# A change to a kernel

A Trainium2 kernel in raw Bass. Each change is traced through the code before it is run; then its result is given, and at the end why.

## The inputs

From the reference program:

~~~python
D_MODEL = 1024
BATCH = 1
SEQ = 512
DEPTH = 2
SSD_D_INNER = D_MODEL
SSD_HEADDIM = 64
SSD_HEADS = SSD_D_INNER // SSD_HEADDIM
SSD_GROUPS = 2
SSD_STATE = 128
SSD_CONV = 5
SSD_CHUNK = 128
MLSTM_D = D_MODEL
MLSTM_HEADS = 8
MLSTM_HEADDIM = MLSTM_D // MLSTM_HEADS
MLSTM_CHUNK = 128
GLA_HEADS = 4
GLA_DK = D_MODEL // 2
GLA_DV = D_MODEL
GLA_HEAD_DK = GLA_DK // GLA_HEADS
GLA_HEAD_DV = GLA_DV // GLA_HEADS
GLA_RANK = 16
GLA_TAU = 16.0
GLA_CHUNK = 64
FFN_DIM = 11 * D_MODEL // 4
FFN_CONV = 3
NORM_EPS = 1e-6
SSD_XBC = SSD_D_INNER + 2 * SSD_GROUPS * SSD_STATE
L0_SPLITS = (SSD_D_INNER, SSD_XBC, 2 * SSD_HEADS, MLSTM_D, MLSTM_D, MLSTM_D, MLSTM_D, 4 * MLSTM_HEADS)
L0_IN = sum(L0_SPLITS)
L0_MIX = SSD_D_INNER + MLSTM_D
L1_SPLITS = (GLA_DK, GLA_DK, GLA_DV, GLA_DV, 2 * GLA_RANK)
L1_IN = sum(L1_SPLITS)
N_EVEN_LAYERS = (DEPTH + 1) // 2
N_ODD_LAYERS = DEPTH // 2
DEPTH_2 = 1
N_HEADS_A = 8
N_KV_HEADS_A = 2
HEAD_DIM_A = 64
IDX_HEADS = 8
IDX_DIM = 64
def setup_inputs(seed=0):
    out = dict(first_inputs(seed))
    for name, value in second_inputs(seed + 1).items():
        if name != "x":
            out[name + "_2"] = value
    return out
def setup_inputs(seed=0):
    import zlib
    import numpy as np
    out = dict(_drawn_inputs(seed))
    spreads = {}
    factors = {'ab_ig_bias': 4.478,
     'g_mix_2': 3.355,
     'b_gate_2': 8.0,
     'g_qa_2': 7.997,
     'g_ka_2': 8.0,
     'g_idx_k_2': 6.44,
     'conv_b_2': 21.535,
     'ln_g_2': 13.498,
     'ln_b_2': 35.763,
     'g_mem_2': 8.0,
     'g_qm_2': 8.0,
     'g_km_2': 8.0,
     'b_rg_2': 64.0,
     'b_re_2': 54.226,
     'g_ffn_2': 5.93}
    for name, (base, spread) in spreads.items():
        noise = np.random.default_rng([zlib.crc32(name.encode()), seed]).standard_normal(out[name].shape)
        drawn = base * np.exp(spread * noise) if base else spread * noise
        out[name] = jnp.asarray(drawn.astype(out[name].dtype))
    for name, factor in factors.items():
        out[name] = (out[name] * factor).astype(out[name].dtype)
    return out
~~~

## The kernel

This version passes the check below. Parts that the changes do not touch are left out, as marked.

~~~python
from contextlib import ExitStack
import numpy as np
import concourse.bass as bass
from concourse import mybir
F32 = mybir.dt.float32
F32R = mybir.dt.float32r
U32 = mybir.dt.uint32
I32 = mybir.dt.int32
ALU = mybir.AluOpType
ACT = mybir.ActivationFunctionType
AX = mybir.AxisListType
P = 128
T = 512
NT = T // P
D = 1024
KD = D // P
BANK = 512
# ... lines 18 to 33 left out
GLA_H, GLA_DK, GLA_DV, GLA_RANK, GLA_TAU, GLA_L = 4, 128, 256, 16, 16.0, 64
# ... lines 35 to 44 left out
NE, EPG, NG, EF = 32, 8, 4, 256
# ... lines 46 to 57 left out
        self.sem, self.base = sem, 0
# ... lines 59 to 72 left out
    k.nc, k.A = nc, A
    seen = {}
    def sb(name, shape, dt=F32, to=ctx):
        seen[name] = seen.get(name, 0) + 1
        name = name if seen[name] == 1 else f"{name}_{seen[name]}"
        return to.enter_context(nc.sbuf_tensor(name, shape, dt))
    def signal(name):
        return Signal(ctx.enter_context(nc.semaphore(name)))
    k.new_count = signal
    k.ps = ctx.enter_context(nc.psum_tensor("ps", [P, NBANKS, BANK], F32))
# ... lines 83 to 85 left out
    k.ident = sb("ident", [P, P])
# ... lines 87 to 95 left out
    k.up_loaded = [signal("up_loaded0"), signal("up_loaded1")]
# ... lines 97 to 108 left out
    k.x_ready = signal("x_ready")
    k.w_hi_ready, k.w_lo_ready, k.h_hi_ready, k.h_lo_ready, k.products = (
        signal(name) for name in ("w_hi_ready", "w_lo_ready", "h_hi_ready", "h_lo_ready", "products"))
# ... lines 112 to 120 left out
    k.sb = signal("step_sb")
# ... lines 122 to 124 left out
def load_weights(k, sp, w, width=None):
    s = sum(k.asked) % 2
    tiles, cols = w.shape[0] // P, w.shape[1]
# ... lines 128 to 136 left out
def setup(k, first, xn, extra, extra_loaded):
    nc, A = k.nc, k.A
    rows = k.h[:, :, :].rearrange("p a b -> p (a b)")[:, 0:7 * P].rearrange("p (g c) -> p g c", g=7)
# ... lines 140 to 224 left out
def norm_rows(k, dve, src, xn, tiles, loaded=None):
# ... lines 226 to 242 left out
def norm_to_cm(k, src, gain, dst, xn, tiles=NT, rows_done=False, loaded=None):
# ... lines 244 to 278 left out
def rest(engine, lo, whole, hi):
    return engine.tensor_tensor(lo, whole, hi.bitcast(F32), ALU.subtract)
def product(nc, out, left, right, start, stop, **more):
    nc.tensor.matmul(out, left[0], right[0], start=start, stop=False, **more)
    nc.tensor.matmul(out, left[0], right[1], start=False, stop=False, **more)
    return nc.tensor.matmul(out, left[1], right[0], start=False, stop=stop, **more)
PIECES = 3
PER_CM = KD // 2
def project(k, jobs, src=None, tiles=NT, after=(), cold=False, vector=None, scalar=None, load=None, split=True, depth=PIECES, held=None, fresh=True, fill=0):
# ... lines 288 to 295 left out
    for j, (w, layout, _) in enumerate(jobs):
        first, cols = len(accs), w.shape[1]
# ... lines 298 to 334 left out
    def part(buffer, p):
        j, rows, cols = pieces[p]
        t, n = rows.stop - rows.start, cols.stop - cols.start
        return buffer[:, p % depth, 0:t * n].rearrange("p (t n) -> p t n", t=t)
    with ExitStack() as own:
# ... lines 340 to 357 left out
        def _(pe):
            fill_wait(k, NBANKS - 1, 2)
            ready, turned = 0, 0 if fresh else KD
            for j, n, rows, p in groups:
# ... lines 362 to 370 left out
                for c in rows:
# ... lines 372 to 379 left out
                    if c >= turned:
                        turned = c + 1
# ... lines 382 to 449 left out
def project_out(k, lhs, tiles, w, gain, next_gain, after=(), scratch=None, x_back=None):
# ... lines 451 to 474 left out
    with ExitStack() as own:
# ... lines 476 to 494 left out
        def _(pe):
            def tile(n, t):
                for half in range(2):
                    last = product(nc, k.ps[:, 2 * t + half, :], [h[:, n % ROWS_HELD, t * P:(t + 1) * P] for h in (l_hi, l_lo)],
                                   [h[:, n % ROWS_HELD, half * BANK:(half + 1) * BANK] for h in (w_hi, w_lo)], n == 0, n == tiles - 1,
                                   skip_group_check=True)
# ... lines 501 to 509 left out
            def turned(t):
# ... lines 511 to 527 left out
        def _(act):
# ... lines 529 to 539 left out
            def result(t):
                if gain is not None:
                    act.wait_ge(*k.products(bulk + t + 1))
                    root_of(t, whole(t), ss, root, k.root_ready)
# ... lines 544 to 551 left out
        def _(dve):
# ... lines 553 to 560 left out
            def result(t):
                if gain is None:
                    dve.wait_ge(*k.products(bulk + t + 1))
                    nc.vector.tensor_tensor(k.x[:, t, :], k.x[:, t, :], whole(t), ALU.add).then_inc(k.x_ready.sem, 1)
                    return
                dve.wait_ge(*k.root_ready(t + 1))
                nc.vector.reciprocal(ss[:, t:t + 1], root[:, t:t + 1])
                dve.drain()
                nc.vector.scalar_tensor_tensor(out=scratch[:, t, :], in0=whole(t), scalar=ss[:, t:t + 1], in1=k.gpost[:, :],
                                               op0=ALU.mult, op1=ALU.mult)
                dve.drain()
                nc.vector.tensor_tensor(k.x[:, t, :], k.x[:, t, :], scratch[:, t, :], ALU.add).then_inc(k.x_ready.sem, 1)
# ... lines 573 to 584 left out
    for signal in (k.w_hi_ready, k.w_lo_ready, k.h_hi_ready, k.h_lo_ready):
        signal.close(tiles)
    k.products.close(bulk + NT)
    for signal in (k.x_ready, k.mean_ready, k.turned_read):
        signal.close(NT)
    for signal in (k.norm_ready, k.acc_ready):
# ... lines 591 to 684 left out
class Stream:
# ... lines 686 to 689 left out
        self.after, self.done = [], []
# ... lines 691 to 731 left out
    def rest(self, dve, p):
        k = self.k
        dve.wait_ge(*k.w_hi_ready(p + 1))
        rest(k.nc.vector, self.part(1, p), self.raw(p), self.part(0, p)).then_inc(k.w_lo_ready.sem, 1)
# ... lines 736 to 781 left out
def front(k, g, keep, b):
# ... lines 783 to 836 left out
    with nc.Block(no_gpsimd_drain=True) as block:
# ... lines 838 to 863 left out
        def _(pe):
# ... lines 865 to 895 left out
            def scores():
                pe.wait_ge(*conv_ready(XT))
                pe.wait_ge(*x_read(4))
                for grp in range(2):
                    for c in range(NT):
                        last = nc.tensor.matmul(k.ps[:, 6 + grp, chunk(c)], b.bc[:, grp, chunk(c)], b.bc[:, 2 + grp, chunk(c)], start=True, stop=True,
                                                skip_group_check=True)
# ... lines 903 to 922 left out
            def mixed(n):
# ... lines 924 to 930 left out
                for j in range(4):
                    at = slice((hg * 4 + j) * SSD_P, (hg * 4 + j + 1) * SSD_P)
                    last = nc.tensor.matmul(k.ps[:, 6, at], b.wt[:, n % 2, chunk(j)], b.xdt[:, 2 * grp + d, at], start=(n % 4 == 0 and j == 0), stop=(n % 4 == 3),
                                            skip_group_check=True)
                last.then_inc(y_done.sem, 1)
            def carried(q, which):
# ... lines 937 to 939 left out
                before = sum(len(ways(m // 2)) for m in range(q)) + which
# ... lines 941 to 1072 left out
        def _(dve):
# ... lines 1074 to 1194 left out
            def carried(q, which):
# ... lines 1196 to 1198 left out
                before = sum(len(ways(m // 2)) for m in range(q)) + which
# ... lines 1200 to 1229 left out
            rest(nc.vector, b.dtg_w[1][:, :, :], b.dtg_raw[:, :, :], b.dtg_w[0][:, :, :]).then_inc(dtg_lo.sem, 1)
# ... lines 1231 to 1294 left out
def mlstm_gates(k, g, r):
# ... lines 1296 to 1302 left out
    with nc.Block(no_gpsimd_drain=True) as block:
# ... lines 1304 to 1337 left out
        def _(dve):
# ... lines 1339 to 1371 left out
            nc.vector.tensor_tensor(r.diag[:, :].rearrange("h (n q) -> h n q", n=H), spread(so[:, :, :, :].rearrange("h s d c -> h (s d c)").rearrange("h (o q) -> h o q", o=1), [H, H, 4 * NT]),
                                    spread(k.ident[0:H, 0:H].rearrange("h (n o) -> h n o", o=1), [H, H, 4 * NT]), ALU.mult).then_inc(k.vc.sem, 1)
# ... lines 1374 to 1399 left out
def mlstm_states(k, r, k_cm, v, cst, kw, o, o_dram):
# ... lines 1401 to 1409 left out
    with nc.Block(no_gpsimd_drain=True) as block:
# ... lines 1411 to 1440 left out
        def _(act):
            act.wait_ge(*k.da(1))
            nc.scalar.copy(r.nm_rows[0:H, :, :], r.nm[:, :, :]).then_inc(k.sa.sem, 1)
            act.wait_ge(*k.da(2))
            nc.scalar.copy(r.si_rows[0:H, :, :], r.si[:, :, :]).then_inc(k.sa.sem, 1)
# ... lines 1446 to 1497 left out
def mlstm_mix(k, g, r, q_cm, k_cm, v, cst, hm, o, sq, ms, b, first_out):
# ... lines 1499 to 1501 left out
    NUM, S, SI, ARG = 0, 3, (4, 7), 5
# ... lines 1503 to 1509 left out
    with nc.Block(no_gpsimd_drain=True) as block:
# ... lines 1511 to 1514 left out
        def _(pe):
# ... lines 1516 to 1521 left out
            def rows(n):
# ... lines 1523 to 1678 left out
    nc, A, sb = k.nc, k.A, k.alloc
# ... lines 1680 to 1779 left out
def load_up(k, sp, w, s, at):
    wt = w.rearrange("(t p) n -> p t n", p=P)
    for half in range(2):
        sp.dma_start(up_slot(k, s)[:, :, half, :], wt[:, :, bass.ds(at + half * FFN, P)]).then_inc(k.up_loaded[s].sem, 16)
# ... lines 1784 to 1790 left out
def ffn(k, layer, gain, next_gain, after):
# ... lines 1792 to 1812 left out
    def wait(engine, signal, i, per, more):
        sem, base = signal(0)
        engine.wait_ge(sem, i * per + (base + more))
# ... lines 1816 to 1820 left out
    def down_parts(n):
        at = [0, 4 * D, 7 * D, 10 * D, 13 * D][n % ROWS_HELD]
        rows, left = area[:, at:at + 2 * D], area[:, at + 2 * D:at + 3 * D]
# ... lines 1824 to 1835 left out
    with ExitStack() as own:
# ... lines 1837 to 1860 left out
        def _(pe):
# ... lines 1862 to 1872 left out
            def tile(n, t):
                rows, left = down_parts(n)
# ... lines 1875 to 1878 left out
            def turned(t):
# ... lines 1880 to 1918 left out
        def _(act):
            def split(i, s):
                wait(act, k.up_loaded[s], i, 32, 32)
                for half in range(2):
                    nc.scalar.copy(up_part(0, s, half), up_slot(k, s)[:, :, half, :]).then_inc(k.w_hi_ready.sem, 1)
# ... lines 1924 to 1935 left out
            def split_down(n):
                if n % 4 == 0:
                    act.wait_ge(k.loaded[landed[n // 4][0]].sem, landed[n // 4][1])
                act.wait_ge(*k.products(FT - 1 if n == 0 else FT if n < ROWS_HELD else FT + n - ROWS_HELD + 1))
                act.wait_ge(*k.vb(2 + n + 1))
                rows, left = down_parts(n)
                nc.scalar.copy(rows[0], down_raw(n)).then_inc(k.w_hi_ready.sem, 1)
                nc.scalar.copy(left[0], g_cm[:, n, :]).then_inc(k.h_hi_ready.sem, 1)
# ... lines 1944 to 1947 left out
            def result(t):
                act.wait_ge(*k.products(FT + bulk + t + 1))
                root_of(t, whole(t), ss, root, k.root_ready)
            def norm(t):
                act.wait_ge(*k.x_ready(t + 1))
                root_of(t, k.x[:, t, :], ss2, root2, k.mean_ready)
            def read_out(t):
                act.wait_ge(*k.acc_ready(2 * t + 1))
                nc.scalar.copy(*turned_half(t, 0)).then_inc(k.turned_read.sem, 1)
            split(0, 0)
            for c in range(KD):
                nc.scalar.copy(h_hi[:, c, :], k.h[:, c, :]).then_inc(k.h_hi_ready.sem, 1)
# ... lines 1960 to 1969 left out
        def _(dve):
            def remainders(i, s):
                for half in range(2):
                    wait(dve, k.w_hi_ready, i, 4, 2 * s + half + 1)
                    rest(nc.vector, up_part(1, s, half), up_slot(k, s)[:, :, half, :], up_part(0, s, half)).then_inc(k.w_lo_ready.sem, 1)
            def down_remainders(n):
                rows, left = down_parts(n)
                dve.wait_ge(*k.w_hi_ready(2 * FT + n + 1))
                rest(nc.vector, rows[1], down_raw(n), rows[0]).then_inc(k.w_lo_ready.sem, 1)
                dve.wait_ge(*k.h_hi_ready(KD + n + 1))
                rest(nc.vector, left[1], g_cm[:, n, :], left[0]).then_inc(k.h_lo_ready.sem, 1)
# ... lines 1981 to 2000 left out
            def result(t):
                dve.wait_ge(*k.root_ready(t + 1))
                nc.vector.reciprocal(ss[:, t:t + 1], root[:, t:t + 1])
                dve.drain()
                nc.vector.scalar_tensor_tensor(out=scratch[:, t, :], in0=whole(t), scalar=ss[:, t:t + 1], in1=k.gpost[:, :],
                                               op0=ALU.mult, op1=ALU.mult)
                dve.drain()
                nc.vector.tensor_tensor(k.x[:, t, :], k.x[:, t, :], scratch[:, t, :], ALU.add).then_inc(k.x_ready.sem, 1)
# ... lines 2009 to 2021 left out
            for c in range(KD):
                dve.wait_ge(*k.h_hi_ready(c + 1))
                rest(nc.vector, h_lo[:, c, :], k.h[:, c, :], h_hi[:, c, :]).then_inc(k.h_lo_ready.sem, 1)
# ... lines 2025 to 2034 left out
    for signal in (k.sa, k.sb, k.va):
# ... lines 2036 to 2043 left out
    for signal in (k.root_ready, k.x_ready, k.mean_ready, k.turned_read):
        signal.close(NT)
    for signal in (k.norm_ready, k.acc_ready):
# ... lines 2047 to 2062 left out
def gla_stream(k, jobs, b):
    nc = k.nc
    H, W = GLA_H, GLA_DV
    S = 1.0 / GLA_TAU
# ... lines 2067 to 2097 left out
    with nc.Block(no_gpsimd_drain=True) as block:
# ... lines 2099 to 2134 left out
        def _(pe):
# ... lines 2136 to 2145 left out
            def decay(i):
# ... lines 2147 to 2152 left out
                rows = slice(32 * d, 32 * d + GLA_RANK)
                nc.tensor.matmul(k.ps[:, 4 + i % 2, :], b.w2[rows, h * P:(h + 1) * P], b.glr[rows, :], start=True, stop=True).then_inc(decayed.sem, 1)
            def turn(u):
# ... lines 2156 to 2163 left out
                last.then_inc(turned.sem, 1)
            def scores(h):
# ... lines 2166 to 2170 left out
                for d in range(2):
                    for t in range(NT):
                        last = nc.tensor.matmul(k.ps[:, 4 + d, tok(t)], b.kd[:, tile(d, h), tok(t)], b.q_in[:, tile(d, h), tok(t)], start=True, stop=True,
                                                skip_group_check=True)
                    last.then_inc(scored.sem, 1)
            def states(g):
# ... lines 2177 to 2180 left out
                for h, d, c, _ in moves(g):
                    rows = slice((c % 2) * GLA_L, (c % 2 + 1) * GLA_L)
# ... lines 2183 to 2247 left out
        def _(act):
            def evacuate(a):
# ... lines 2250 to 2253 left out
                if j < 2:
                    nc.scalar.copy(b.v[:, t, j * BANK:(j + 1) * BANK], st.bank(a)).then_inc(k.acc_free.sem, 1)
                else:
                    nc.scalar.activation(b.r[:, a - 16, :], st.bank(a), ACT.Silu).then_inc(k.acc_free.sem, 1)
# ... lines 2258 to 2267 left out
            nc.scalar.copy(b.glr_w[0], k.glr_raw[:, :, :]).then_inc(glr_hi.sem, 1)
            for c in range(KD):
                nc.scalar.copy(b.h_hi[:, c, :], k.h[:, c, :]).then_inc(k.h_hi_ready.sem, 1)
                if c in (2, 5):
                    st.cast(act, c // 3, 1)
            for p in range(NP + 1):
                if p + LA < NP:
                    st.cast(act, p + LA, 1)
                if p == 0:
                    act.wait_ge(*k.products(1))
                    nc.scalar.copy(b.glr[:, :], k.ps[0:GLR_W, 7, :]).then_inc(glr_ready.sem, 1)
# ... lines 2279 to 2307 left out
                if p in TURNS:
                    u = TURNS[p]
                    d, h = order[u]
                    act.wait_ge(*turned(u + 1))
                    nc.scalar.copy(b.kw[:, u, :], k.ps[:, 4 + u % 2, :]).then_inc(kwt_ready.sem, 1)
# ... lines 2313 to 2320 left out
        def _(dve):
# ... lines 2322 to 2387 left out
            rest(nc.vector, b.glr_w[1], k.glr_raw[:, :, :], b.glr_w[0]).then_inc(glr_lo.sem, 1)
            for c in range(KD):
                dve.wait_ge(*k.h_hi_ready(c + 1))
                rest(nc.vector, b.h_lo[:, c, :], k.h[:, c, :], b.h_hi[:, c, :]).then_inc(k.h_lo_ready.sem, 1)
# ... lines 2392 to 2438 left out
    nc, A, sb = k.nc, k.A, k.alloc
# ... lines 2440 to 2470 left out
def attends(k, causal, memory, s, pt):
    nc = k.nc
    A, M = causal, memory
# ... lines 2474 to 2477 left out
    first = {(kind.heads, t): min(n for n, u in enumerate(units) if u[0] is kind and u[1] == t) for kind in (A, M) for t in range(NT)}
# ... lines 2479 to 2481 left out
    A.at, M.at = 0, NT * A.heads
    A.bank, M.bank = lambda t: AV + t % 2, lambda t: MV
# ... lines 2484 to 2491 left out
    with nc.Block(no_gpsimd_drain=True) as block:
        @block.tensor
        def _(pe):
# ... lines 2495 to 2499 left out
            def turned(n):
# ... lines 2501 to 2572 left out
        def _(act):
            def out(n):
                kind, t, h = units[n]
                if kind is A:
# ... lines 2577 to 2579 left out
                    nc.scalar.copy(pt[:, n % 2, 0:kind.keys_of(t)], k.ps[:, TB + n % 2, 0:kind.keys_of(t)]).then_inc(k.sb.sem, 1)
# ... lines 2581 to 2626 left out
    half = HD // 2
# ... lines 2628 to 2673 left out
def turn_heads(k, rot, cm, index, padded, km, km_cm):
    nc = k.nc
    alone = [(PAIR_K + 2 * g + side, NQ + g, side) for g in range(NKV) for side in range(2)] + [(INDEX + PAIR_KI + side, QK_HEADS + NIDX, side) for side in range(2)]
    def turned(c):
# ... lines 2678 to 2680 left out
    tiles = PAIRS + MH
    with nc.Block(no_gpsimd_drain=True) as block:
# ... lines 2683 to 2688 left out
        def _(dve):
# ... lines 2690 to 2692 left out
            for c in range(1, tiles, 2):
                dve.wait_ge(*k.pa(c + 1))
                nc.vector.tensor_copy(*turned(c)).then_inc(k.vb.sem, 1)
# ... lines 2696 to 2718 left out
        def _(act):
            for c in range(0, tiles, 2):
                act.wait_ge(*k.pa(c + 1))
                nc.scalar.copy(*turned(c)).then_inc(k.sa.sem, 1)
# ... lines 2723 to 2773 left out
    tiles = range(1, NT)
    for step in range(TOPK // 8):
# ... lines 2776 to 2852 left out
def merge(k, branches, weights, gates, tmp, after, held):
# ... lines 2854 to 2868 left out
    with ExitStack() as own:
# ... lines 2870 to 2905 left out
        def _(dve):
            def remainders(p):
# ... lines 2908 to 2910 left out
                rest(nc.vector, w_lo[:, p % PIECES, :], raw(p), w_hi[:, p % PIECES, :]).then_inc(k.w_lo_ready.sem, 1)
# ... lines 2912 to 2933 left out
        def _(act):
            for p, (b, c) in enumerate(pieces):
# ... lines 2936 to 2940 left out
                nc.scalar.copy(w_hi[:, p % PIECES, :], raw(p)).then_inc(k.w_hi_ready.sem, 1)
# ... lines 2942 to 2958 left out
def mixers2(k, next_gain, after):
    nc, A, sb = k.nc, k.A, k.alloc
# ... lines 2961 to 2966 left out
    with ExitStack() as c:
# ... lines 2968 to 3059 left out
        turned = scratch[:, 0:NT, :]
# ... lines 3061 to 3083 left out
def route(k, wr, r, rows, rows_dram, prefetch):
# ... lines 3085 to 3089 left out
    with nc.Block(no_gpsimd_drain=True) as block:
        @block.sync
        def _(sp):
            sp.dma_start(rows_dram.rearrange("(t p) d -> p t d", p=P), rows).then_inc(k.param_loaded.sem, 16)
# ... lines 3094 to 3103 left out
        def _(pe):
            pe.wait_ge(*k.weights_loaded(32))
            for t in range(NT):
                for c in range(KD):
                    last = nc.tensor.matmul(k.ps[:, 0, t * n:(t + 1) * n], k.h[:, c, t * P:(t + 1) * P], wr[:, c, :], start=(c == 0), stop=(c == KD - 1),
                                            skip_group_check=True)
            last.then_inc(k.pa.sem, 1)
        @block.vector
        def _(dve):
            def first(out, values, top, w, fall):
# ... lines 3114 to 3165 left out
            nc.scalar.activation(ex[:, :, 0:NG], ex[:, :, 0:NG], ACT.Exp).then_inc(k.sa.sem, 1)
            act.wait_ge(*k.va(2))
            nc.scalar.activation(m2[:, :, :], m2[:, :, :], ACT.Exp).then_inc(k.sa.sem, 1)
    k.ga.close(1)
    k.pa.close(1)
    k.va.close(2)
    k.sa.close(2)
    k.param_loaded.close(16)
    k.weights_loaded.close(32)
SLOTS = 2 * T
ROWS = 96
# ... lines 3177 to 3182 stand in the diff
        @block.sync
        def _(sp):
            sp.wait_ge(*k.sa(1))
            sp.dma_start(y_dram[NE * ROWS:, :].rearrange("(s p) d -> p s d", p=ROWS),
                         zeros[0:ROWS, :].rearrange("p (o d) -> p o d", o=1).to_broadcast([ROWS, NB - NE, D])).then_inc(y_zeroed, 16)
        @block.tensor
        def _(pe):
            ps = k.ps[:, 0, :]
            for t in range(NT):
                for before in range(t):
                    nc.tensor.matmul(ps[:, t * NE:(t + 1) * NE], k.ones[:, :], r.both[:, before, :], start=(before == 0), stop=False, skip_group_check=True)
                nc.tensor.matmul(ps[:, t * NE:(t + 1) * NE], k.tri[0][:, :], r.both[:, t, :], start=(t == 0), stop=True, skip_group_check=True)
            for t in range(NT):
                nc.tensor.matmul(ps[:, NT * NE:(NT + 1) * NE], k.ones[:, :], r.both[:, t, :], start=(t == 0), stop=(t == NT - 1), skip_group_check=True)
            nc.tensor.matmul(ps[:, (NT + 1) * NE:(NT + 1) * NE + 1], k.tri[0][:, :], k.ones[:, 0:1], start=True, stop=True,
                             skip_group_check=True).then_inc(k.pa.sem, 1)
            pe.wait_ge(*k.va(1))
            for n in range(2 * NT):
                last = nc.tensor.matmul(k.ps[0:ROWS, 1, 0:NB], r.is_slot[:, n, :], r.is_block[:, n, :], start=(n == 0), stop=(n == 2 * NT - 1))
            last.then_inc(k.pb.sem, 1)
        @block.vector
        def _(dve):
            nc.vector.memset(zeros[:, :], 0.0).then_inc(k.sa.sem, 1)
# ... lines 3206 to 3270 left out
            nc.vector.tensor_scalar(r.before_last[:, :], r.count[:, :], -1.0, None, ALU.add)
            nc.vector.tensor_scalar(r.expert[:, :], r.expert_f[:, :, 0], float(NE - 1), None, ALU.min)
            dve.wait_ge(*k.pb(1))
            nc.vector.tensor_copy(r.token[0:ROWS, :], k.ps[0:ROWS, 1, 0:NB])
    k.pa.close(1)
    k.va.close(1)
    k.pb.close(1)
    k.sa.close(1)
def at_block(n, times=1, more=0):
    if isinstance(n, tuple):
        return n[0] * (2 * times) + (n[1] * times + more)
# ... lines 3282 to 3296 stand in the diff
        step(0)
        step(1)
        with engine.Fori(1, NB // 2 - 1) as i:
            with engine.If(i <= before):
                step((i, 0, NB))
                step((i, 1, NB))
        step((before, 2, 4))
        step((before, 3, 4))
    def later(n, d):
# ... lines 3306 to 3311 stand in the diff
            def expert_of(n):
# ... lines 3313 to 3320 stand in the diff
                return isinstance(n, tuple) and n[1] >= 2 and n[2] == 4
            def store(n):
                sp.wait_ge(e.y_ready, at_block(n, 1, 1))
# ... lines 3324 to 3342 stand in the diff
        def _(pool):
            def step(n):
                s = side(n)
                if not early(n, 2):
                    pool.wait_ge(e.turned, at_block(n, 1, -1))
                nc.gpsimd.tensor_copy(e.slot_token[0:ROWS, s:s + 1], r.token[0:ROWS, bass.ds(at_block(n), 1)] if isinstance(n, tuple) else r.token[0:ROWS, n:n + 1])
                pool.drain()
                nc.gpsimd.indirect_dma_start(e.rows[0:ROWS, s, :], None, rows_dram, bass.IndirectOffsetOnAxis(ap=e.slot_token[0:ROWS, s:s + 1], axis=0))\
                    .then_inc(e.gathered[s], 16)
            each_block(pool, pair_before_last(nc.gpsimd), step)
            pool.drain()
        @block.tensor
        def _(pe):
            def turn_rows(n):
                s = side(n)
                pe.wait_ge(e.gathered[s], pair(n, 16))
# ... lines 3359 to 3377 stand in the diff
                pe.wait_ge(e.hid_split, at_block(n, 1, 1))
                if not early(n, 1):
                    pe.wait_ge(e.y_ready, at_block(n))
                for half in range(2):
                    for j in range(FTE):
                        last = product(nc, k.ps[0:ROWS, YB + half, :], [h[:, s, j * ROWS:(j + 1) * ROWS] for h in (e.hid_hi, e.hid_lo)],
                                       [w[:, s, j, half * BANK:(half + 1) * BANK] for w in (e.dn_hi, e.dn_lo)], j == 0, j == FTE - 1)
                last.then_inc(e.down_done, 1)
            def step(n):
                if inside(n, 1):
                    first(later(n, 1))
# ... lines 3389 to 3407 stand in the diff
                if not early(n, 2):
# ... lines 3409 to 3479 stand in the diff
    tiles = out.rearrange("o (t p) d -> p (o t) d", p=P)
    with nc.Block(no_gpsimd_drain=True) as block:
        @block.gpsimd
        def _(pool):
            for n in range(2 * NT):
                at = (n % 2) * NT + n // 2
                nc.gpsimd.indirect_dma_start(picked[:, n, :], None, y_dram, bass.IndirectOffsetOnAxis(ap=r.row[:, at:at + 1], axis=0))\
                    .then_inc(r.row_picked[n], 16)
            for n in range(2 * NT):
                pool.wait_ge(r.row_picked[n], 16)
            pool.drain()
# ... lines 3491 to 3513 left out
def moe(k, out):
    nc, A, sb = k.nc, k.A, k.alloc
    with ExitStack() as c:
# ... lines 3517 to 3519 left out
        r.lg, r.ex, r.oneg, r.m1, r.m2, r.one1, r.one2, r.tmp, r.both = (
            sb("moe_" + name, [P, NT, w], to=c) for name, w in (("logits", NG + NE), ("ex", NG), ("group", NG), ("share1", 1), ("share2", 1),
                                                                ("one1", NE), ("one2", NE), ("tmp", 2), ("both", NE)))
# ... lines 3523 to 3525 left out
        r.blocks, r.end, r.start = (sb("moe_" + name, [P, NE], to=c) for name in ("blocks", "block_end", "block_start"))
# ... lines 3527 to 3530 left out
        r.total = sb("moe_total", [P, 1], to=c)
        r.row = sb("moe_row", [P, 2 * NT], I32, to=c)
        r.token_id = sb("moe_token_id", [P, NT], to=c)
        r.is_slot = sb("moe_is_slot", [P, 2 * NT, ROWS], to=c)
        r.is_block = sb("moe_is_block", [P, 2 * NT, NB], to=c)
        r.ended = sb("moe_ended", [P, NB, NE], to=c)
        r.expert_f = sb("moe_expert_f", [P, NB, 1], to=c)
        r.expert = sb("moe_expert", [P, NB], I32, to=c)
        r.pairs = sb("moe_pairs", [P, NB // 2], to=c)
        r.count = sb("moe_count", [P, 1], to=c)
        r.before_last = sb("moe_before_last", [P, 1], I32, to=c)
# ... lines 3542 to 3562 stand in the diff
        rows_dram = nc.dram_tensor("normalised_rows", (T, D), F32, kind="Internal").ap()
# ... lines 3564 to 3570 stand in the diff
        experts(k, r, rows_dram, y_dram, up, dn, e)
        picked = k.ring[:, :, :].rearrange("p s n -> p (s n)").rearrange("p (n d) -> p n d", n=2 * NT)
        combine(k, r, y_dram, picked, out)
def build(nc, A, out):
    with ExitStack() as ctx:
        k = open_kernel(nc, ctx, A)
        k.ytmp = k.alloc("y_tmp", [P, NT, D])
        with ExitStack() as early:
            k.glr_raw = k.alloc("gate_rows_w", [P, KD, GLR_W], to=early)
            layer0(k, A["norm_g"][0, 2], [ffn_first(k, 0)])
# ... lines 3581 to 3586 left out
    half = HD // 2
# ... lines 3588 to 3604 left out
~~~

## The check

Each version is built for the chip and then run in the instruction-level simulator with its race detector on. The run must end, and the outputs must be finite and agree with the reference within bounds. A version can fail by a data race, a semaphore race, a deadlock, NaN or inf, wrong values, a read of memory that it has not written, or a refusal by the build. The simulator fills memory that was never written with NaN and refuses most reads of bytes that still belong to an earlier tile.

## Change 1, to the kernel above

~~~diff
--- before.py
+++ after.py
@@ -3177,6 +3177,12 @@
 MOST = -(-T // ROWS)
 NB = 2 * -(-(NE + SLOTS // ROWS) // 2)
 FTE = EF // P
+WHOLE = 2
+SPLITS = (KD - WHOLE) // 2
+SPLIT_ROWS, WHOLE_ROWS = slice(0, SPLITS), slice(SPLITS, KD // 2)
+X_SPLIT = ((0, NT), (NT, KD - WHOLE))
+def up_rows(w):
+    return w.rearrange("e (t p b) n -> e p t (b n)", p=P, b=2)
 def place(k, r, zeros, y_dram, y_zeroed):
     nc = k.nc
     with nc.Block(no_gpsimd_drain=True) as block:
@@ -3282,15 +3288,17 @@
     return n * times + more
 def experts(k, r, rows_dram, y_dram, up, dn, e):
     nc, A = k.nc, k.A
-    wu = A["w_up_2"][0].rearrange("e (t p) n -> e p t n", p=P)
+    wu = up_rows(A["w_up_2"][0])
     wd = A["w_down_2"][0].rearrange("e (t p) n -> e p t n", p=P)
-    XB, UB, YB = 0, 2, 4
+    XB, UB, YB, HB = 0, 2, 4, 6
     def side(n):
         return n[1] % 2 if isinstance(n, tuple) else n % 2
     def early(n, before):
         return not isinstance(n, tuple) and n < before
     def pair(n, per):
         return n[0] * per + (n[1] // 2 + 1) * per if isinstance(n, tuple) else (n // 2 + 1) * per
+    def pairs_before(n):
+        return n[0] * 16 + 16 * (n[1] // 2) if isinstance(n, tuple) else 16 * (n // 2)
     def pair_before_last(queue):
         return queue.value_load(r.before_last[0:1, 0:1], min_val=0, max_val=NB // 2 - 2)
     def each_block(engine, before, step):
@@ -3306,6 +3314,13 @@
         return (n[0], n[1] + d, n[2]) if isinstance(n, tuple) else n + d
     def inside(n, d):
         return n[1] + d < n[2] if isinstance(n, tuple) else n + d >= 0
+    def up_runs(ap):
+        return ap.rearrange("p (t b) n -> p t (b n)", b=2)
+    def turned_x(first, last):
+        half = first // NT
+        return k.ps[:, XB + half, (first % NT) * ROWS:(last - half * NT) * ROWS].rearrange("p (c m) -> p c m", m=ROWS)
+    def turned_hidden():
+        return k.ps[:, HB, 0:FTE * ROWS]
     with nc.Block(no_gpsimd_drain=True) as block:
         @block.sync
         def _(sp):
@@ -3313,8 +3328,8 @@
                 at = at_block(n)
                 one = r.expert[0:1, bass.ds(at, 1)] if isinstance(n, tuple) else r.expert[0:1, at:at + 1]
                 return nc.sync.value_load(one, min_val=0, max_val=NE - 1)
-            def load_up(n, expert):
-                sp.dma_start(up[side(n)], wu[bass.ds(expert, 1)].rearrange("o p t n -> p (o t) n")).then_inc(e.up_loaded[side(n)], 16)
+            def load_up(n, expert, tiles, signal):
+                sp.dma_start(up_runs(up[side(n)])[:, tiles, :], wu[bass.ds(expert, 1)].rearrange("o p t n -> p (o t) n")[:, tiles, :]).then_inc(signal[side(n)], 16)
             def load_down(n, expert):
                 sp.dma_start(dn[side(n)], wd[bass.ds(expert, 1)].rearrange("o p t n -> p (o t) n")).then_inc(e.down_loaded[side(n)], 16)
             def of_last_pair(n):
@@ -3324,19 +3339,22 @@
                 sp.dma_start(y_dram[bass.ds(at_block(n, ROWS), ROWS), :] if isinstance(n, tuple) else y_dram[n * ROWS:(n + 1) * ROWS, :],
                              e.y[0:ROWS, side(n), :]).then_inc(e.y_ended if of_last_pair(n) else e.y_stored[side(n)], 16)
             def step(n):
-                if inside(n, -1) and inside(n, 1):
-                    expert = expert_of(later(n, 1))
-                    sp.wait_ge(e.down_split, at_block(n))
-                    load_down(later(n, 1), expert)
-                if inside(n, 2):
+                more = inside(n, 2)
+                if more:
                     expert = expert_of(later(n, 2))
-                    sp.wait_ge(e.up_done, at_block(n, 1, 1))
-                    load_up(later(n, 2), expert)
-                if inside(n, -1):
-                    store(later(n, -1))
+                    sp.wait_ge(e.up_split, at_block(n, SPLITS, SPLITS))
+                    load_up(later(n, 2), expert, SPLIT_ROWS, e.up_loaded)
+                if inside(n, -2):
+                    store(later(n, -2))
+                if more:
+                    sp.wait_ge(e.whole_done, at_block(n, 1, 1))
+                    load_up(later(n, 2), expert, WHOLE_ROWS, e.whole_loaded)
+                    sp.wait_ge(e.down_split, at_block(n, 1, 1))
+                    load_down(later(n, 2), expert)
             before = pair_before_last(nc.sync)
             sp.wait_ge(e.y_zeroed, 16)
             each_block(sp, before, step)
+            store((before, 2, 4))
             store((before, 3, 4))
             sp.wait_ge(e.y_ended, 32)
         @block.gpsimd
@@ -3359,19 +3377,32 @@
                 if not early(n, 1):
                     pe.wait_ge(e.x_ready, at_block(n))
                 for c in range(KD):
-                    last = nc.tensor.transpose(k.ps[:, XB + c // NT, (c % NT) * ROWS:(c % NT + 1) * ROWS], e.rows[0:ROWS, s, c * P:(c + 1) * P], k.ident[0:ROWS, 0:ROWS])
+                    features = e.rows[0:ROWS, s, (c // 2) * 2 * P:(c // 2 + 1) * 2 * P].rearrange("r (p b) -> r b p", b=2)[:, c % 2, :]
+                    last = nc.tensor.transpose(k.ps[:, XB + c // NT, (c % NT) * ROWS:(c % NT + 1) * ROWS], features, k.ident[0:ROWS, 0:ROWS])
                 last.then_inc(e.turned, 1)
             def first(n):
                 s = side(n)
+                out = k.ps[0:ROWS, UB + s, :]
                 pe.wait_ge(e.x_ready, at_block(n, 1, 1))
-                pe.wait_ge(e.up_loaded[s], pair(n, 16))
+                pe.wait_ge(e.whole_loaded[s], pair(n, 16))
                 if not early(n, 2):
                     pe.wait_ge(e.hidden, at_block(n, 1, -1))
-                for m in range(2 * FTE):
-                    for c in range(KD):
-                        last = nc.tensor.matmul(k.ps[:, UB + s, m * ROWS:(m + 1) * ROWS], up[s][:, c, m * P:(m + 1) * P], e.x[:, s, c, :],
-                                                start=(c == 0), stop=(c == KD - 1), skip_group_check=True)
-                last.then_inc(e.up_done, 1)
+                for c in range(WHOLE):
+                    last = nc.tensor.matmul(out, e.x_whole[:, s, c, :], up[s][:, KD - WHOLE + c, :], start=(c == 0), stop=False)
+                last.then_inc(e.whole_done, 1)
+                for q in range(SPLITS):
+                    pe.wait_ge(e.up_split, at_block(n, SPLITS, q + 1))
+                    for c in (2 * q, 2 * q + 1):
+                        last = product(nc, out, [x[:, s, c, :] for x in (e.x_hi, e.x_lo)], [w[:, c, :] for w in (e.up_hi, e.up_lo)], False, c == 2 * SPLITS - 1)
+                    last.then_inc(e.up_done, 1)
+            def turn_hidden(n):
+                s = side(n)
+                pe.wait_ge(e.hidden, at_block(n, 1, 1))
+                if not early(n, 1):
+                    pe.wait_ge(e.hid_split, at_block(n))
+                for j in range(FTE):
+                    last = nc.tensor.transpose(turned_hidden()[:, j * ROWS:(j + 1) * ROWS], e.hid[0:ROWS, s, j * P:(j + 1) * P], k.ident[0:ROWS, 0:ROWS])
+                last.then_inc(e.hid_turned, 1)
             def second(n):
                 s = side(n)
                 pe.wait_ge(e.down_split, at_block(n, 1, 1))
@@ -3389,19 +3420,43 @@
                 if inside(n, 2):
                     turn_rows(later(n, 2))
                 second(n)
+                if inside(n, 1):
+                    turn_hidden(later(n, 1))
             fill_wait(k, NBANKS - 1, 3)
             turn_rows(0)
             first(0)
             turn_rows(1)
+            turn_hidden(0)
             each_block(pe, pair_before_last(nc.tensor), step)
         @block.scalar
         def _(act):
+            def split_up(n, q):
+                s = side(n)
+                if q == 0:
+                    act.wait_ge(e.up_loaded[s], pair(n, 16))
+                if not early(n, 1):
+                    act.wait_ge(e.up_done, at_block(n, SPLITS, q + 1 - SPLITS))
+                nc.scalar.copy(e.up_hi[:, 2 * q:2 * q + 2, :], up[s][:, 2 * q:2 * q + 2, :]).then_inc(e.up_cast, 1)
+            def split_x(n):
+                s = side(n)
+                act.wait_ge(e.turned, at_block(n, 1, 1))
+                if not early(n, 2):
+                    act.wait_ge(e.up_done, at_block(n, SPLITS, -SPLITS))
+                for first, end in X_SPLIT:
+                    last = nc.scalar.copy(e.x_hi[:, s, first:end, :], turned_x(first, end))
+                last.then_inc(e.x_cast, 1)
             def silu(n):
                 s = side(n)
-                act.wait_ge(e.up_done, at_block(n, 1, 1))
+                act.wait_ge(e.up_done, at_block(n, SPLITS, SPLITS))
                 if not early(n, 2):
                     act.wait_ge(e.hidden, at_block(n, 1, -1))
-                nc.scalar.activation(e.silu[:, s, :], k.ps[:, UB + s, 0:FTE * ROWS], ACT.Silu).then_inc(e.silu_ready, 1)
+                nc.scalar.activation(e.silu[0:ROWS, s, :], k.ps[0:ROWS, UB + s, 0:EF], ACT.Silu).then_inc(e.silu_ready, 1)
+            def split_hidden(n):
+                s = side(n)
+                act.wait_ge(e.hid_turned, at_block(n, 1, 1))
+                if not early(n, 2):
+                    act.wait_ge(e.down_done, at_block(n, 1, -1))
+                nc.scalar.copy(e.hid_hi[:, s, :], turned_hidden()).then_inc(e.hid_cast, 1)
             def split_down(n):
                 s = side(n)
                 act.wait_ge(e.down_loaded[s], pair(n, 16))
@@ -3409,71 +3464,94 @@
                     act.wait_ge(e.down_done, at_block(n, 1, -1))
                 for j in range(FTE):
                     nc.scalar.copy(e.dn_hi[:, s, j, :], dn[s][:, j, :]).then_inc(e.down_cast, 1)
-            def split_hidden(n):
+            def result(n):
                 s = side(n)
-                act.wait_ge(e.hidden, at_block(n, 1, 1))
-                if not early(n, 2):
-                    act.wait_ge(e.down_done, at_block(n, 1, -1))
-                nc.scalar.copy(e.hid_hi[:, s, :], e.hid[:, s, :]).then_inc(e.hid_cast, 1)
-            def step(n):
-                s = side(n)
-                if inside(n, 1):
-                    silu(later(n, 1))
-                    split_hidden(later(n, 1))
                 act.wait_ge(e.down_done, at_block(n, 1, 1))
                 if not early(n, 2):
-                    act.wait_ge(e.y_stored[s], at_block_pairs(n))
+                    act.wait_ge(e.y_stored[s], pairs_before(n))
                 for half in range(2):
                     last = nc.scalar.copy(e.y[0:ROWS, s, half * BANK:(half + 1) * BANK], k.ps[0:ROWS, YB + half, :])
                 last.then_inc(e.y_ready, 1)
+            def step(n):
                 if inside(n, 1):
                     split_down(later(n, 1))
-            def at_block_pairs(n):
-                return n[0] * 16 + 16 * (n[1] // 2) if isinstance(n, tuple) else 16 * (n // 2)
+                if inside(n, 2):
+                    split_up(later(n, 2), 0)
+                    split_up(later(n, 2), 1)
+                if inside(n, 1):
+                    silu(later(n, 1))
+                if inside(n, 2):
+                    split_x(later(n, 2))
+                    split_up(later(n, 2), 2)
+                result(n)
+                if inside(n, 1):
+                    split_hidden(later(n, 1))
+            for q in range(SPLITS):
+                split_up(0, q)
+            split_x(0)
             split_down(0)
+            split_up(1, 0)
+            split_up(1, 1)
             silu(0)
+            split_x(1)
+            split_up(1, 2)
             split_hidden(0)
             each_block(act, pair_before_last(nc.scalar), step)
         @block.vector
         def _(dve):
+            def split_up(n, q):
+                s = side(n)
+                dve.wait_ge(e.up_cast, at_block(n, SPLITS, q + 1))
+                rest(nc.vector, e.up_lo[:, 2 * q:2 * q + 2, :], up[s][:, 2 * q:2 * q + 2, :], e.up_hi[:, 2 * q:2 * q + 2, :]).then_inc(e.up_split, 1)
             def columns(n):
                 s = side(n)
                 dve.wait_ge(e.turned, at_block(n, 1, 1))
                 if not early(n, 2):
-                    dve.wait_ge(e.up_done, at_block(n, 1, -1))
-                for half in range(2):
-                    c = slice(half * NT, (half + 1) * NT)
-                    last = nc.vector.tensor_copy(e.x[:, s, c, :], k.ps[:, XB + half, 0:NT * ROWS].rearrange("p (c m) -> p c m", c=NT))
+                    dve.wait_ge(e.up_done, at_block(n, SPLITS, -SPLITS))
+                dve.wait_ge(e.x_cast, at_block(n, 1, 1))
+                nc.vector.tensor_copy(e.x_whole[:, s, :, :], turned_x(KD - WHOLE, KD))
+                for first, end in X_SPLIT:
+                    last = rest(nc.vector, e.x_lo[:, s, first:end, :], turned_x(first, end), e.x_hi[:, s, first:end, :])
                 last.then_inc(e.x_ready, 1)
             def gated(n):
                 s = side(n)
                 dve.wait_ge(e.silu_ready, at_block(n, 1, 1))
                 if not early(n, 2):
-                    dve.wait_ge(e.hid_split, at_block(n, 1, -1))
-                nc.vector.tensor_tensor(e.hid[:, s, :], e.silu[:, s, :], k.ps[:, UB + s, FTE * ROWS:2 * FTE * ROWS], ALU.mult).then_inc(e.hidden, 1)
-            def split(n):
+                    dve.wait_ge(e.hid_turned, at_block(n, 1, -1))
+                nc.vector.tensor_tensor(e.hid[0:ROWS, s, :], e.silu[0:ROWS, s, :], k.ps[0:ROWS, UB + s, EF:2 * EF], ALU.mult).then_inc(e.hidden, 1)
+            def split_hidden(n):
+                s = side(n)
+                dve.wait_ge(e.hid_cast, at_block(n, 1, 1))
+                rest(nc.vector, e.hid_lo[:, s, :], turned_hidden(), e.hid_hi[:, s, :]).then_inc(e.hid_split, 1)
+            def split_down(n):
                 s = side(n)
                 for j in range(FTE):
                     dve.wait_ge(e.down_cast, at_block(n, FTE, j + 1))
                     last = rest(nc.vector, e.dn_lo[:, s, j, :], dn[s][:, j, :], e.dn_hi[:, s, j, :])
                 last.then_inc(e.down_split, 1)
-            def split_hidden(n):
-                s = side(n)
-                dve.wait_ge(e.hid_cast, at_block(n, 1, 1))
-                rest(nc.vector, e.hid_lo[:, s, :], e.hid[:, s, :], e.hid_hi[:, s, :]).then_inc(e.hid_split, 1)
             def step(n):
                 if inside(n, 1):
+                    split_down(later(n, 1))
+                if inside(n, 2):
+                    split_up(later(n, 2), 0)
+                    split_up(later(n, 2), 1)
+                if inside(n, 1):
                     gated(later(n, 1))
-                    split_hidden(later(n, 1))
                 if inside(n, 2):
                     columns(later(n, 2))
+                    split_up(later(n, 2), 2)
                 if inside(n, 1):
-                    split(later(n, 1))
+                    split_hidden(later(n, 1))
+            for q in range(SPLITS):
+                split_up(0, q)
             columns(0)
-            split(0)
+            split_down(0)
+            split_up(1, 0)
+            split_up(1, 1)
             gated(0)
+            columns(1)
+            split_up(1, 2)
             split_hidden(0)
-            columns(1)
             each_block(dve, pair_before_last(nc.vector), step)
 def combine(k, r, y_dram, picked, out):
     nc = k.nc
@@ -3542,21 +3620,24 @@
         r.token = sb("moe_token", [P, NB], I32, to=c)
         r.row_picked = [k.new_count(f"row_picked{n}").sem for n in range(2 * NT)]
         e = Kernel()
-        e.rows = sb("expert_rows", [P, 2, D], to=c)
-        e.x = sb("expert_x", [P, 2, KD, ROWS], to=c)
-        e.silu = sb("expert_silu", [P, 2, FTE * ROWS], to=c)
-        e.hid = sb("expert_hid", [P, 2, FTE * ROWS], to=c)
+        e.rows, e.y = (k.ytmp[:, 2 * n:2 * n + 2, :] for n in range(2))
+        e.x_hi, e.x_lo = (sb("expert_x_" + name, [P, 2, KD - WHOLE, ROWS], F32R, c) for name in ("hi", "lo"))
+        e.x_whole = sb("expert_x_whole", [P, 2, WHOLE, ROWS], to=c)
+        e.up_hi, e.up_lo = (sb("expert_up_" + name, [P, KD - WHOLE, BANK], F32R, c) for name in ("hi", "lo"))
+        flat_h = k.h[:, :, :].rearrange("p c t -> p (c t)")
+        e.silu, e.hid = (flat_h[:, n * 2 * EF:(n + 1) * 2 * EF].rearrange("p (s f) -> p s f", s=2) for n in range(2))
         e.dn_hi, e.dn_lo = (sb("expert_down_" + name, [P, 2, FTE, D], F32R, c) for name in ("hi", "lo"))
         e.hid_hi, e.hid_lo = (sb("expert_hid_" + name, [P, 2, FTE * ROWS], F32R, c) for name in ("hi", "lo"))
-        e.zeros = sb("zeros", [P, D], to=c)
-        e.y = sb("expert_y", [P, 2, D], to=c)
+        e.zeros = flat_h[:, 4 * EF:4 * EF + D]
         e.slot_token = sb("expert_slot_token", [P, 2], I32, to=c)
-        e.up_loaded, e.down_loaded, e.gathered, e.y_stored = (
-            [k.new_count(f"{name}{s}").sem for s in range(2)] for name in ("expert_up_loaded", "expert_down_loaded", "rows_gathered", "y_stored"))
+        e.up_loaded, e.whole_loaded, e.down_loaded, e.gathered, e.y_stored = (
+            [k.new_count(f"{name}{s}").sem for s in range(2)] for name in ("expert_up_loaded", "expert_whole_loaded", "expert_down_loaded", "rows_gathered", "y_stored"))
         e.y_zeroed, e.y_ended = (k.new_count(name).sem for name in ("y_zeroed", "y_ended"))
-        e.turned, e.x_ready, e.up_done, e.silu_ready, e.hidden, e.down_cast, e.down_split, e.hid_cast, e.hid_split, e.down_done, e.y_ready = (
-            k.new_count(name).sem for name in ("rows_turned", "columns_ready", "up_done", "silu_ready", "hidden_ready", "down_cast", "down_split", "hidden_cast",
-                                               "hidden_split", "down_done", "y_ready"))
+        e.turned, e.x_cast, e.x_ready, e.up_cast, e.up_split, e.whole_done, e.up_done, e.silu_ready, e.hidden, e.hid_turned = (
+            k.new_count(name).sem for name in ("rows_turned", "columns_cast", "columns_ready", "up_cast", "up_split", "whole_done", "up_done", "silu_ready",
+                                               "hidden_ready", "hidden_turned"))
+        e.down_cast, e.down_split, e.hid_cast, e.hid_split, e.down_done, e.y_ready = (
+            k.new_count(name).sem for name in ("down_cast", "down_split", "hidden_cast", "hidden_split", "down_done", "y_ready"))
         down = sb("moe_down", [P, 2, FTE, D], to=c)
         up = [k.ring[:, s, :].rearrange("p (t n) -> p t n", t=KD) for s in range(2)]
         dn = [down[:, s, :, :] for s in range(2)]
@@ -3564,7 +3645,8 @@
         y_dram = nc.dram_tensor("expert_results", (NB * ROWS, D), F32, kind="Internal").ap()
         def first_experts(sp):
             for n in range(2):
-                sp.dma_start(up[n], A["w_up_2"][0][n].rearrange("(t p) n -> p t n", p=P)).then_inc(e.up_loaded[n], 16)
+                for tiles, signal in ((SPLIT_ROWS, e.up_loaded), (WHOLE_ROWS, e.whole_loaded)):
+                    sp.dma_start(up[n].rearrange("p (t b) n -> p t (b n)", b=2)[:, tiles, :], up_rows(A["w_up_2"][0])[n][:, tiles, :]).then_inc(signal[n], 16)
                 sp.dma_start(dn[n], A["w_down_2"][0][n].rearrange("(t p) n -> p t n", p=P)).then_inc(e.down_loaded[n], 16)
         route(k, wr, r, k.ytmp[:, :, :], rows_dram, first_experts)
         place(k, r, e.zeros, y_dram, e.y_zeroed)
~~~

### Trace

1. Hunks in order.
 - Constants and `up_rows`: WHOLE=2, SPLITS=3, SPLIT_ROWS 0:3, WHOLE_ROWS 3:4, X_SPLIT (0,4),(4,6); weight row = t*256+2p+b.
 - `experts` head: `wu` relaid, HB=6, `pairs_before`, `up_runs`, `turned_x` (banks 0,1), `turned_hidden` (bank 6).
 - SP: up load in two parts on `up_loaded`/`whole_loaded`; down load moved to n+2; store moved to n-2, with one extra final store.
 - PE: strided transposes, swapped operands in `first` (banks 2,3), new `turn_hidden`.
 - ACT and DVE: `split_up`, `split_x`, changed `columns`, hidden split from PSUM, new order.
 - `moe`: `e.rows`, `e.y` in `k.ytmp`; `silu`, `hid`, `zeros` in `k.h`; new buffers and semaphores; prefetch split.

2. Do weight rows and turned features agree? Tile c=2t+b on partition p holds row t*256+2p+b. `turn_rows` takes `(c // 2) * 2 * P` onward, "r (p b) -> r b p", index c%2: feature (c//2)*256+2p+c%2. For c=0: 0,2,4,...; c=1: 1,3,...; c=7: 769,771,.... They agree. `up_runs` joins b and n, 1024 contiguous floats in SBUF and in DRAM, and both prefetch parts use the same map.

3. Shapes in `first`. `out` is ps[0:96, 2+s, 0:512], stationary x_whole[:, s, c, :] is [128,96], moving up[s][:, 6+c, :] is [128,512]; the result is 96x512, one bank exactly. The first of the two fp32 matmuls has start=True; the products of tiles 0..5 pass start False, and only c==5 has stop. Tiles 6,7 plus 0..5 cover all eight. Could a mix of fp32 and F32R passes break the sum? PSUM accumulates fp32 where the bits are set, and all output columns were written by the first matmul. No other matmul opens bank 2+s between them. Gate columns 0:256 and value columns 256:512 match the old order m=0,1 and 2,3.

4. Hidden transpose: hid[0:96, s, 128 columns] to bank 6 columns 0:96 and 96:192, giving [128, j*96+row], the layout `second` reads from `hid_hi`. Rows 96..127 of hid and silu are never read, so stale `k.h` bytes there do not matter.

5. `turned_x`: (0,4) gives bank 0 columns 0:384; (4,6) half 1, 0:192; (6,8) half 1, 192:384. ACT casts both parts, then DVE waits `x_cast` before touching the banks, so the two never collide there. Each `rest` has one PSUM input and one SBUF input, legal for VectorE. PE rewrites only after `x_ready` >= n, which DVE raises after its last read.

6. Single-buffered `up_hi`/`up_lo`. `split_up(1,0)` waits `up_done` >= 3-2=1, that is block 0's q=0 product; (1,1) waits 2; (1,2) waits 3; (2,0) waits 4. The product implied `up_split`, so DVE's read of the old hi is also over. DVE writes lo after `up_cast`, which follows that wait. PE reads after `up_split` >= 3n+q+1. DVE's order (0,0..2),(1,0),(1,1),(1,2),(2,0).. matches the counts.

7. Reloading up[s]. SP step 0 waits `up_split` >= 3 before loading tiles 0..5 of block 2; ACT's raw reads precede `up_cast`, which DVE waited for. Tiles 6,7 are read by PE only, and SP waits `whole_done` >= 1. Does PE read tiles 0..5 raw? No, only up_hi/up_lo. Each side's load semaphore has one DMA in flight: the next follows a wait by the consumer of the former. For the middle trip (i=3,d=1): block 7 is handled, the load is block 9, `at_block`=6*3+3+3=24=3*8, and pair((3,3),16)=80 is the fifth side-1 load (1,3,5,7,9). Right.

8. Down: load moves to n+2 after `down_split` >= n+1, when both ACT and DVE have read dn[s]. dn_hi reuse is still held by `down_done` >= n-1. Blocks 0,1 come from the prefetch and step 0 fetches block 2; none is skipped or loaded twice.

9. Buffers by parity. split_x and columns wait `up_done` >= 3(n-1), so block n-2's products and whole matmuls are finished (PE completes matmuls in order, as the Trainium skill's TensorE page states). `gated` waits `hid_turned` >= n-1 for hid; `silu` waits `hidden` >= n-1 for silu and, with PE's own wait, for bank 2+s. hid_hi waits `down_done` >= n-1. Bank 6 is rewritten after `hid_split` >= n, the last reader. Banks 4,5 keep the `y_ready` wait.

10. Deadlock at the start? PE: turn_rows(0), first(0), turn_rows(1), turn_hidden(0). ACT: casts (0,*), x(0), down(0), (1,0),(1,1), silu(0), x(1), (1,2), hidden(0). DVE: the same with columns and gated. x_cast=1 gives x_ready=1; first(0) raises `up_done` 1,2,3 which release ACT's (1,0),(1,1), silu; DVE's gated(0) comes before columns(1), so turn_hidden(0) gets hidden=1. turned=2 precedes split_x(1). No instruction needs a later one.

11. Deadlock in the steady step n? SP loads split tiles n+2 first, needing up_split(n), finished in step n-2 of DVE. ACT's split_up(n+2) needs those and first(n+1), whose whole tiles SP fetched in step n-1. The store of n-2 needs result(n-2), which ACT reaches after split_up(n,2), loaded at SP step n-2. Then result(n) needs that store of n-2, issued early in SP step n. Does the store come before SP waits `whole_done`/`down_split`? Yes, it stands between the two load parts. PE second(n) needs split_hidden(n), at the end of step n-1. The chain always points backwards.

12. Ends. Steps 0,1 store nothing; (1,0) stores block 0 at row 192-192=0. (before,2,4) has inside(n,2): 4<4 false, stores (before,0); (before,3) stores (before,1); then (before,2),(before,3) go to `y_ended`, 32. result's `pairs_before` for (before,2) is 16(before+1), all earlier stores of that side, so they too are over by then.

13. Overlays. `k.ytmp` is the source of route's DMA into `rows_dram`. Could a gather or y overwrite it too soon? The wait on `param_loaded` is in left-out lines; but the gather reads the `rows_dram` that this same DMA writes, and place's block lies between. In `k.h` (4096 floats) silu 0:512, hid 512:1024, zeros 1024:2048 are disjoint; the router matmul's read of `k.h` ended in route's block. The zeros DMA in flight reads only its own range, and SP waits `y_zeroed` before any store.

14. Space: added 9216+1536+24576=35328 bytes, removed 8192+6144+1536+1536+4096+8192=29696; growth 5632 bytes per partition. The total cannot be formed from printed lines. Bank 6 is free of the fill's bank NBANKS-1 if NBANKS is 8.

15. Weighing: no fault was found. The riskiest new access is the single `up_hi`/`up_lo` pair shared by successive blocks; `act.wait_ge(e.up_done, at_block(n, SPLITS, q + 1 - SPLITS))` closes it. The remaining doubt is the space total and left-out lines. The version is expected to pass.

Verdict before the run: it passes the check (chance of passing: 83 in 100).

### Result

The version passed the check. It also gave the right result on a Trainium2 chip.

## Why change 1 passed

A near version failed with a data race:

~~~text
PsumBankConflict: PSUM bank conflict (core 0): Activation READ(ps) and the earlier DVE READ(ps) both use PSUM bank 1, partitions 0-31, and nothing orders them: the earlier instruction is DVE instruction #2007 and engine Activation is only synchronized with DVE instructions through #2003.
Prior Instruction I-17000 : DVE TensorCopy wait:S[rows_turned]>=1 out=[dt.float32@expert_x_whole_set:[[384, 128], [1, 192]]] in=[dt.float32@ps_set+704:[[4096, 128], [1, 192]]] 
Current Instruction I-16790 : ACT TensorCopy out=[dt.float32r@expert_x_hi_set+384:[[1152, 128], [1, 192]]] in=[dt.float32@ps_set+512:[[4096, 128], [1, 192]]]  update:S[columns_cast]++1
~~~

From that version to this one:

~~~diff
--- before.py
+++ after.py
@@ -3509,6 +3509,6 @@
                 if not early(n, 2):
                     dve.wait_ge(e.up_done, at_block(n, SPLITS, -SPLITS))
+                dve.wait_ge(e.x_cast, at_block(n, 1, 1))
                 nc.vector.tensor_copy(e.x_whole[:, s, :, :], turned_x(KD - WHOLE, KD))
-                dve.wait_ge(e.x_cast, at_block(n, 1, 1))
                 for first, end in X_SPLIT:
                     last = rest(nc.vector, e.x_lo[:, s, first:end, :], turned_x(first, end), e.x_hi[:, s, first:end, :])
~~~

The easiest place to break is PSUM bank 1, which both ACT and DVE read in the same phase. For bank 1, `split_x` casts `turned_x(4, 6)`, columns 0:192, and `columns` copies `turned_x(KD - WHOLE, KD)`, columns 192:384. Both wait for the same `e.turned`, so nothing but `dve.wait_ge(e.x_cast, at_block(n, 1, 1))` keeps them apart.

The near version has that wait one line later, after the `x_whole` copy. Its message names the pair: DVE TensorCopy I-17000 with only `wait:S[rows_turned]>=1`, reading `ps_set+704` (512+192), and ACT I-16790, reading `ps_set+512` and raising `columns_cast`. The columns are disjoint, but both lie in bank 1.

The rule comes from the message and from the Trainium skill's PSUM page: two engines in one bank and quadrant must be ordered, reads against reads and disjoint columns included. The chip raises `PSUM_COLLISION` and mostly returns wrong data for colliding reads; the near version was not run on a chip in what is printed.

Here the wait precedes all of DVE's reads, and PE rewrites the banks only after `x_ready`, so each bank has one user at a time.

The trace in hindsight. The forecast was right. Step 5 decided it: "DVE waits `x_cast` before touching the banks, so the two never collide there" is exactly what the near version lacks. Recounted: `at_block` for block 7 gives 24, `pair((3,3),16)` gives 80, `split_up(2,0)` waits 4, growth is 35328 − 29696 = 5632 bytes. Step 15 picked the shared `up_hi`/`up_lo` pair as riskiest; the printed run points to the `x_cast` wait instead, which step 5 had closed. Step 13's `param_loaded` wait and step 14's space total rested on left-out lines, and step 14 supposed NBANKS is 8; the pass settles the space total and shows no failure from the other two.

To carry over. When a change lets ACT and DVE both read a PSUM bank after the same PE signal, check that one engine's wait on the other stands before its first read of that bank, even where the columns are disjoint and both only read.
